# A change to a kernel

A Trainium2 kernel in raw Bass. Each change is traced through the code before it is run; then its result is given, and at the end why.

## The inputs

From the reference program:

~~~python
D_MODEL = 1024
BATCH = 1
SEQ = 256
DEPTH = 4
N_MIXERS = 3
N_GDN = (DEPTH + 2) // 3
N_SB = (DEPTH + 1) // 3
N_DSA = DEPTH // 3
D_FF = 2816
NORM_EPS = 1e-6
ROPE_THETA = 500000.0
Q_BLOCK = 128
GDN_HEADS = 8
GDN_HEAD_DIM = 128
GDN_DIM = GDN_HEADS * GDN_HEAD_DIM
GDN_CONV = 4
GDN_CHUNK = 64
GDN_IN = 4 * GDN_DIM + 2 * GDN_HEADS
SB_HEADS = 8
SB_HEAD_DIM = 128
SB_DIM = SB_HEADS * SB_HEAD_DIM
DSA_HEADS = 8
DSA_Q_RANK = 384
DSA_KV_RANK = 256
DSA_ROPE_DIM = 32
DSA_NOPE_DIM = 96
DSA_QK_DIM = DSA_ROPE_DIM + DSA_NOPE_DIM
DSA_V_DIM = 128
DSA_IDX_HEADS = 8
DSA_IDX_DIM = 64
DSA_TOPK_MAX = 256
DSA_IN = DSA_Q_RANK + DSA_KV_RANK + DSA_ROPE_DIM + DSA_IDX_DIM + DSA_IDX_HEADS
DEPTH_2 = 2
GRID_W = 64
CTX_LEN = 256
N_SUB = 3
NA_HEADS = 8
NA_HEAD_DIM = 64
NA_KH = 8
NA_KW = 16
ML_HEADS = 4
ML_HEAD_DIM = 128
ML_CHUNK = 128
ROPE_THETA_2 = 10000.0
SG_CHUNK = 128
SG_WIDTH = 2048
SG_GROUPS = 8
NA_WIDTH = NA_HEADS * NA_HEAD_DIM
ML_WIDTH = ML_HEADS * ML_HEAD_DIM
def setup_inputs(seed=0):
    out = dict(first_inputs(seed))
    for name, value in second_inputs(seed + 1).items():
        if name != "x":
            out[name + "_2"] = value
    return out
def setup_inputs(seed=0):
    import zlib
    import numpy as np
    out = dict(_drawn_inputs(seed))
    spreads = {}
    factors = {'dsa_cq_norm': 3.309,
     'dsa_ckv_norm': 8.0,
     'dsa_kidx_norm': 3.391,
     'na_rpb_2': 47.613,
     'ml_head_g_2': 8.0,
     'sg_ln_g_2': 8.0,
     'sg_ln_b_2': 40.959,
     'sg_b_s_2': 3.888}
    for name, (base, spread) in spreads.items():
        noise = np.random.default_rng([zlib.crc32(name.encode()), seed]).standard_normal(out[name].shape)
        drawn = base * np.exp(spread * noise) if base else spread * noise
        out[name] = jnp.asarray(drawn.astype(out[name].dtype))
    for name, factor in factors.items():
        out[name] = (out[name] * factor).astype(out[name].dtype)
    return out
~~~

## The kernel

This version passes the check below. Parts that the changes do not touch are left out, as marked.

~~~python
import math
import concourse.bass as bass
from concourse import mybir
from contextlib import ExitStack
FP32 = mybir.dt.float32
FP32R = mybir.dt.float32r
ALU = mybir.AluOpType
ACT = mybir.ActivationFunctionType
AX = mybir.AxisListType
P = 128
D = 1024
KD = D // P
T = 256
TT = T // P
# ... lines 15 to 112 left out
def build(nc, A, out):
# ... lines 114 to 147 left out
    xn = sb("xn", [P, TT, D])
# ... lines 149 to 204 left out
        before = load - RING
# ... lines 206 to 246 left out
    def square_act(act, at, q, k=0, src=x_sb):
# ... lines 248 to 263 left out
        nc.scalar.activation(xn[:, t, cols], src[:, t, cols], ACT.Square, scale=float(D) ** -0.5,
# ... lines 265 to 278 left out
    def scale_dve(q, src, row=False):
        t, h, cols = QUARTERS[q]
        if row:
            ins = nc.vector.scalar_tensor_tensor(out=xn[:, t, cols], in0=src[:, t, cols], scalar=rstd[:, t:t + 1],
                                                 in1=f_row[:, cols], op0=ALU.mult, op1=ALU.mult)
        else:
            ins = nc.vector.tensor_scalar(xn[:, t, cols], src[:, t, cols], rstd[:, t:t + 1], None, ALU.mult)
# ... lines 286 to 308 left out
    def norm_dve(dve, at, after, src=x_sb):
# ... lines 310 to 363 left out
    def norm_pe(pe, at, t, k=0):
        n = at["norm"] + k
        for q in (2 * t, 2 * t + 1):
            pe.wait_ge(xn_ready, NQ * n + q + 1)
            for c in range(4):
                col = (4 * (q % 2) + c) * P
                ins = nc.tensor.transpose(ps[:, 4 + q, c * P:(c + 1) * P], xn[:, t, col:col + P], ident)
            ins.then_inc(turned, 1)
    def spin(n, bank=0):
        for c in range(n):
            nc.tensor.matmul(ps[:, bank, (c % 4) * P:(c % 4 + 1) * P], ident, col(C_ONES), start=True, stop=True)
# ... lines 375 to 531 left out
    def ffn_pe(pe, at):
        f0 = NFT * at["ffn"]
        step = 2 * RING
# ... lines 535 to 595 left out
        if last_step(at) in MIXERS:
            if at["n"] >= 8:
                pe.wait_ge(x_ready, NQ * (at["update"] - 1) + 3)
            spin(14, 2)
        elif at["n"] < 8 and at["update"]:
            spin(4)
        elif at["n"] == 11:
            pe.wait_ge(x_ready, NQ * (at["update"] - 1) + 3)
            spin(14, 2)
        norm_pe(pe, at, 1)
        if at is PLACES[0]:
            rows_pe(pe)
            spin(12, 3)
        elif at["n"] < 8:
            spin(2)
        elif at["n"] == CTX_FFN:
            pe.wait_ge(x_ready, NQ * (at["update"] - 1) + 3)
            spin(20, 2)
        elif at["n"] == CTX_FFN + 1:
            pe.wait_ge(ctx_ready, 3)
            spin(24, 2)
        else:
            spin(12, 2)
# ... lines 619 to 791 left out
    def add_to_x(dve, at, done, dst, factor, row=None, signal=None):
        for q, (t, h, cols) in enumerate(QUARTERS):
            dve.wait_ge(*done[q])
            src = ps[:, q, :]
            if row is not None:
                gated = xn[:, t, cols] if signal is None else silu[:, 0:2, :].rearrange("p a b -> p (a b)")
# ... lines 798 to 858 left out
        before = (NQ - 1) * MIXERS.index(at)
# ... lines 860 to 879 left out
    g_Ti = xn[:, :, :].rearrange("p t d -> p (t d)").rearrange("p (g c) -> p g c", c=GW)
# ... lines 881 to 937 left out
    def level_part(ap, lv):
        heads = ap.rearrange("p (h c) -> p h c", c=P)
        return heads[0:HALF, :, HALF:P] if lv == LEVELS - 1 else heads
# ... lines 941 to 965 left out
    def gdn_pe(pe, at):
# ... lines 967 to 1155 left out
        def out_rows(t):
            pe.wait_ge(gdn_on, TT * j + t + 1)
            for h in range(2):
                for c in range(4):
                    ins = nc.tensor.transpose(ps[:, 4 + 2 * t + h, c * P:(c + 1) * P],
                                              xn[:, t, (4 * h + c) * P:(4 * h + c + 1) * P], ident)
# ... lines 1162 to 1284 left out
    def gdn_dve(dve, at):
# ... lines 1286 to 1288 left out
        step = dve_steps.done
# ... lines 1290 to 1302 left out
        def squares(t):
            step(dve, nc.vector.tensor_tensor(g_sq, g_tok[:, t, 0:2 * D], g_tok[:, t, 0:2 * D], ALU.mult))
            nc.vector.tensor_reduce(g_ss[:, 16 * t:16 * t + 16], g_sq.rearrange("p (c d) -> p c d", d=P), AX.X,
# ... lines 1306 to 1365 left out
        step(dve, nc.vector.scalar_tensor_tensor(out=g_g, in0=g_in, scalar=0.0, in1=g_t1, op0=ALU.max, op1=ALU.add))
# ... lines 1367 to 1379 left out
        step(dve, nc.vector.scalar_tensor_tensor(out=g_nb, in0=g_beta[:, 8:16], scalar=-1.0, in1=g_eg[:, 8:16],
                                                 op0=ALU.mult, op1=ALU.mult))
# ... lines 1382 to 1395 left out
        for hg in range(HG):
            dve.wait_ge(gdn_ops, 4 * j + hg + 1)
            nc.vector.tensor_copy(xn[:, 0, hg * GW:(hg + 1) * GW], ps[:, 2 + hg, :]).then_inc(gdn_o, 1)
        update(*SCHED[-1])
        def out_squares(t):
# ... lines 1401 to 1403 left out
            step(dve, nc.vector.tensor_tensor(g_osq, xn[:, t, :], xn[:, t, :], ALU.mult))
            nc.vector.tensor_reduce(g_oss[:, 8 * t:8 * t + 8], g_osq.rearrange("p (c d) -> p c d", d=P), AX.X, ALU.add)\
                .then_inc(gdn_ss, 1)
            dve.wait_ge(gdn_ss, 4 * j + 2 + t + 1)
        def out_gate(t):
            dve.wait_ge(gdn_rs, 4 * j + 2 + t + 1)
            step(dve, nc.vector.tensor_tensor(wide(xn[:, t, :]), wide(xn[:, t, :]),
                                              bc_last(g_oss[:, 8 * t:8 * t + 8], P), ALU.mult))
            nc.vector.tensor_tensor(xn[:, t, :], xn[:, t, :], g_z[:, t, :], ALU.mult).then_inc(gdn_on, 1)
        out_squares(0)
        for hg in range(HG):
            o = xn[:, 1, hg * GW:(hg + 1) * GW]
# ... lines 1416 to 1422 left out
        for hg in range(HG):
            o = xn[:, 1, hg * GW:(hg + 1) * GW]
# ... lines 1425 to 1898 left out
    def dsa_dve(dve, at):
        norm_copy_dve(dve, at)
        def step(ins):
            dve_steps.done(dve, ins)
# ... lines 1903 to 1966 left out
        for i in range(GH + 1):
            if i < GH:
# ... lines 1969 to 1974 left out
                nc.vector.tensor_reduce(d_nm[:, n:n + 1], s[:, 0:P], AX.X, ALU.max, negate=True)
                nc.vector.tensor_reduce(d_nm[:, n + 1:n + 2], s[:, P:SC], AX.X, ALU.max, negate=True)\
# ... lines 1977 to 1988 left out
        def step(ins):
            pool_steps.done(pool, ins)
# ... lines 1991 to 2016 left out
    m_w = [arena[:, 0:KD * MC].rearrange("p (k c) -> p k c", k=KD),
           xn[:, :, :].rearrange("p t d -> p (t d)").rearrange("p (k c) -> p k c", k=KD)]
# ... lines 2019 to 2149 left out
    def final_act(act, at):
        for t in range(TT):
            act.wait_ge(x_ready, NQ * (at["update"] - 1) + 2 * t + 2)
            nc.scalar.activation(xn[:, t, :], x_sb[:, t, :], ACT.Square, accum_out=sumsq[:, t:t + 1])\
# ... lines 2154 to 2202 left out
    def sgu_pe(pe, at):
        norm_pe(pe, at, 0)
        spin(12)
# ... lines 2206 to 2267 left out
    def squares(t):
        return xn[:, :, :].rearrange("p t d -> p (t d)")
    def sgu_dve(dve, at):
        step = dve_steps.done
# ... lines 2272 to 2277 left out
        for t in range(TT):
            step(dve, nc.vector.tensor_reduce(sg_mean[:, t:t + 1], sg_v[:, t, :], AX.X, ALU.add))
# ... lines 2280 to 2304 left out
    MH, MW = 4, P
# ... lines 2306 to 2312 left out
    e_qb = car.take(TT, MH * MW)
    e_kb = car.take(4, MH * MW)
    e_vb = car.take(4, MH, MX + 3)
    e_ob = car.take(TT, MH * MW)
    e_g = car.take(4, 16)
    e_qT = car.take(MH, T)
    e_kT = car.take(MH, T)
    e_C = car.take(2 * MH, MX + 3)
    e_o = car.take(MH, MX + 3)
    car = Carve()
    e_rm = car.take(2, MH * P)
    e_ka = car.take(2, MH * P)
# ... lines 2325 to 2329 left out
    e_sT = xn[:, :, MH * P:D]
# ... lines 2331 to 2342 left out
    e_hss = e_s[:, 488:496]
# ... lines 2344 to 2360 left out
    even_y = sem("even_y")
    ml_gates = sem("ml_gates")
    ml_exps = sem("ml_exps")
    ml_sums = sem("ml_sums")
    ml_rot = sem("ml_rot")
    ml_T = sem("ml_T")
    ml_Ts = sem("ml_Ts")
    ml_ka = sem("ml_ka")
    ml_U = sem("ml_U")
    ml_C = sem("ml_C")
    ml_R = sem("ml_R")
    ml_w = sem("ml_w")
    ml_we2 = sem("ml_we2")
    ml_on = sem("ml_on")
    ml_o = sem("ml_o")
    ml_rs = sem("ml_rs")
    EVEN_LOADS = [[14, 8, 9], [6, 7, 10], [11, 12, 13], [2, 3, 0], [1, 4, 5]]
    EVEN_AT = {q: (n, m) for n, qs in enumerate(EVEN_LOADS) for m, q in enumerate(qs)}
    def even_products():
        made = []
        def add(q, side):
            if q == 14:
                for i in range(2):
                    made.append((14, False, side, i, e_g[:, 2 * side + i, :], ACT.Copy, 1.0))
                return
            name, c = ("qa", "ka", "va", "qb", "kb", "vb", "ob")[q // 2], q % 2
            for i in range(2):
                cols = slice(c * CH, (c + 1) * CH)
                tile = 2 * side + i
                if name == "qa":
                    to = (e_qaT[:, 2 * c + i, :], ACT.Copy, float(NDH) ** -0.5)
                elif name == "ka":
                    to = (e_kaT[:, 2 * c + i, side * T:(side + 1) * T], ACT.Copy, 1.0)
                elif name == "va":
                    to = (e_va[:, tile, cols], ACT.Copy, 1.0)
                elif name == "qb":
                    to = (e_qb[:, i, cols], ACT.Copy, 1.0)
                elif name == "kb":
                    to = (e_kb[:, tile, cols], ACT.Copy, float(MW) ** -0.5)
                elif name == "vb":
                    to = (e_vb[:, tile, 2 * c:2 * c + 2, 0:MW], ACT.Copy, 1.0)
                else:
                    to = (e_ob[:, i, cols], ACT.Exp, -1.0)
                made.append((q, name in ("qa", "ka"), side, i, *to))
        for q, side in ((14, 0), (8, 0), (9, 0), (6, 0), (7, 0), (14, 1), (8, 1), (9, 1), (10, 1), (11, 1), (10, 0), (11, 0),
                        (12, 0), (13, 0), (2, 1), (3, 1), (2, 0), (3, 0), (0, 0), (1, 0), (4, 1), (5, 1), (4, 0), (5, 0)):
            add(q, side)
        made[1], made[2] = made[2], made[1]
        return made
    EVEN = even_products()
    EVEN_ENDS = [1 + max(i for i, p in enumerate(EVEN) if EVEN_AT[p[0]][0] == n) for n in range(5)]
    def even_after(*names):
        return 1 + max(i for i, p in enumerate(EVEN) if (p[0], p[2]) in names)
    GATES_0, KEYS_0, QUERIES = even_after((14, 0)), even_after((8, 0), (9, 0)), even_after((6, 0), (7, 0))
    GATES_1, KEYS_1 = even_after((14, 1)), even_after((8, 1), (9, 1))
    VALUES = even_after((10, 0), (11, 0), (10, 1), (11, 1))
    CTX_ENDS = 1 + max(i for i, p in enumerate(EVEN) if p[2])
    def even_sp(sp, at):
        final = [a for a in PLACES if a["kind"] == "final"][0]
        sp.wait_ge(x_ready, NQ * (final["update"] + 1))
        row_load(sp, PLACES[-1])
        w = A["mix_w_in_2"][0].rearrange("(k p) c -> p k c", p=P)
        for n in range(5):
            g = at["load"] + n
            wait_slot_free(sp, g)
            for m in range(3):
                q = EVEN_LOADS[n][m]
                width = CH if q < 14 else 16
                sp.dma_start(part(g, m)[:, 0:KD * width].rearrange("p (k c) -> p k c", k=KD),
                             w[:, :, q * CH:q * CH + width]).then_inc(load_done[g % RING], 16)
        w_out_sp(sp, at, 5, A["mix_w_out_2"][0])
    def even_pool(pool, at):
        norm_pool(pool, at, 0)
        norm_pool(pool, at, 1)
        rpb = A["na_rpb_2"]
        rel_rows, rel_cols = rpb.shape[2], rpb.shape[3]
        size = rpb_copies.shape[1]
        pool.dma_start(rpb_copies, rpb.rearrange("a h r c -> (a h r c)").partition_broadcast(GRID))\
            .then_inc(even_copies, 16)
        pool.wait_ge(even_copies, 16)
# ... lines 2441 to 2447 stand in the diff
                pool.wait_ge(even_m, 2 * (h - 1))
            for i in range(4):
                dst = e_bias[(i % 2) * GRID:(i % 2 + 1) * GRID, h % 2, i // 2, :].rearrange("p (a c) -> p a c", a=4)
                src = bass.AP(tensor=rpb_copies.tensor,
                              offset=(h * rel_rows + rel_rows // 2 - i) * rel_cols + rel_cols // 2,
                              ap=[[size - 1, GRID], [rel_cols, 4], [1, GRID]])
                pool.dma_start(dst, src).then_inc(even_bias[h % 2], 16)
    def even_pe(pe, at):
        norm_pe(pe, at, 0)
        spin(12)
        def product(n):
            q, is_T, side, i = EVEN[n][:4]
            load, m = EVEN_AT[q]
            if n == min(i for i, p in enumerate(EVEN) if EVEN_AT[p[0]][0] == load):
                wait_loaded(pe, at["load"] + load)
            if n >= 2:
                pe.wait_ge(even_s, n - 1)
            h = e_hx if side else hT
            width = CH if q < 14 else 16
            w = part(at["load"] + load, m)[:, 0:KD * width].rearrange("p (k c) -> p k c", k=KD)
            for k in range(KD):
                if is_T:
                    ins = nc.tensor.matmul(ps[:, n % 2, 0:T], w[:, k, i * P:(i + 1) * P], h[:, k, :],
                                           start=(k == 0), stop=(k == KD - 1))
                else:
                    ins = nc.tensor.matmul(ps[:, n % 2, 0:width], h[:, k, i * P:(i + 1) * P], w[:, k, :],
                                           start=(k == 0), stop=(k == KD - 1))
            ins.then_inc(even_ps, 1)
        def to_columns(n):
            src, t = ((e_qb, 0), (e_qb, 1), (e_kb, 0), (e_kb, 1))[n]
            pe.wait_ge(ml_rot, n + 1)
            for c in range(MH):
                ins = nc.tensor.transpose(ps[:, 4 + n, c * P:(c + 1) * P], src[:, t, c * MW:(c + 1) * MW], ident)
            ins.then_inc(ml_T, 1)
        def gate_sums():
            pe.wait_ge(ml_gates, 2)
            lf = e_lf.rearrange("p (s d h) -> p s d h", s=4, d=2)
            b = ps[:, 2, 0:32].rearrange("p (s d h) -> p s d h", s=4, d=2)
            for d in range(2):
                nc.tensor.matmul(b[:, :, d, :], col(C_UPPER if d == 0 else C_FROM), lf[:, :, d, :], start=True, stop=True)
            nc.tensor.matmul(ps[:, 2, 32:64], col(C_ONES), e_lf, start=True, stop=True)
            for s in range(4):
                ins = nc.tensor.matmul(ps[0:8, 2, 64 + s:65 + s], e_lf[:, 8 * s:8 * s + 8], col(C_ONES, 1),
                                       start=True, stop=True)
            ins.then_inc(ml_sums, 1)
        def gate_rows():
            pe.wait_ge(ml_gates, 3)
            for s in range(4):
                ins = nc.tensor.transpose(ps[0:8, 3, s * P:(s + 1) * P], e_we[:, 8 * s:8 * s + 8], ident)
            ins.then_inc(ml_sums, 1)
        def gate_maxima():
            pe.wait_ge(ml_gates, 4)
            nc.tensor.matmul(ps[:, 2, 128:160], consts[0:8, C_ONES:C_ONES + P], e_md, start=True, stop=True)\
                .then_inc(ml_sums, 1)
        def update(s, d):
            n = 2 * s + d
            pe.wait_ge(ml_ka, n + 1)
            if n == 0:
                pe.wait_ge(ml_Ts, 4)
                pe.wait_ge(even_s, VALUES)
            else:
                pe.wait_ge(ml_C, n)
            for h in range(MH):
                ins = nc.tensor.matmul(ps[:, 4 + h // 2, (h % 2) * MX:(h % 2 + 1) * MX], e_ka[:, n % 2, h * P:(h + 1) * P],
                                       e_vb[:, TILE[d][s], h, 0:MX], start=True, stop=True)
            ins.then_inc(ml_U, 1)
        def weigh(n):
            s, d = 2 + n // 2, n % 2
            tile = TILE[d][s]
            q = [e_qT[:, h, tile * P:(tile + 1) * P] for h in range(MH)]
            if n:
                pe.wait_ge(ml_on, n)
            pe.wait_ge(ml_C, 2 * (s - 1) + d + 1)
            for h in range(MH):
                r = e_r[:, 8 * s + 4 * d + h:8 * s + 4 * d + h + 1]
                nc.tensor.matmul(ps[:, 2, h * P:(h + 1) * P], r.to_broadcast([P, P]), ident, start=True, stop=True)
                nc.tensor.matmul(ps[:, 3, h * P:(h + 1) * P], q[h], e_kT[:, h, tile * P:(tile + 1) * P],
                                 start=True, stop=True)
                ins = nc.tensor.matmul(ps[:, 6 + h // 2, (h % 2) * MX:(h % 2 + 1) * MX], q[h],
                                       e_C[:, 4 * d + h, 0:MX], start=True, stop=True)
            ins.then_inc(ml_R, 1)
        def turn_weights(n):
            pe.wait_ge(ml_w, 2 * n + 2)
            for h in range(MH):
                ins = nc.tensor.transpose(ps[:, 2, h * P:(h + 1) * P], e_rm[:, n % 2, h * P:(h + 1) * P], ident)
            ins.then_inc(ml_R, 1)
        def weighted(n):
            tile = TILE[n % 2][2 + n // 2]
            pe.wait_ge(ml_we2, 2 * n + 2)
            pe.wait_ge(ml_o, n + 1)
            for h in range(MH):
                ins = nc.tensor.matmul(ps[:, 6 + h // 2, (h % 2) * MX:(h % 2 + 1) * MX],
                                       e_sT[:, n % 2, h * P:(h + 1) * P], e_vb[:, tile, h, 0:MX], start=True, stop=True)
            ins.then_inc(ml_R, 1)
        for n in range(len(EVEN)):
            if n == GATES_1 - 2:
                pe.wait_ge(hT_ready, h_before(at) + TT + NQ)
            if n == 0:
                wait_h(pe, at, 0)
            if n == 2:
                norm_pe(pe, at, 1)
                gate_pe(pe, at)
                wait_h(pe, at, 1)
            product(n)
            if n == KEYS_0 + 1:
                gate_wait_pe(pe, at)
                for t in range(TT):
                    norm_pe(pe, at, t, 1)
            if n == 14:
                to_columns(0)
                to_columns(1)
            if n == 15:
                gate_sums()
            if n == 16:
                to_columns(2)
                to_columns(3)
            if n == 17:
                gate_rows()
            if n == 19:
                gate_maxima()
            if 24 <= n < 28:
                update(*divmod(n - 24, 2))
            if n in (32, 36):
                update(2, n // 36)
            if n in (28, 32, 36, 40):
                weigh((n - 28) // 4)
            if n in (30, 34, 38, 42):
                turn_weights((n - 30) // 4)
            if n in (31, 35, 39, 43):
                weighted((n - 31) // 4)
        units = 2 * NH
        def unit(u):
            h, t = divmod(u, 2)
            return h, t, slice((h % 2) * NDH, (h % 2 + 1) * NDH)
        def scores(u):
            h, t, rows = unit(u)
            if u >= 3:
                pe.wait_ge(even_e, u - 2)
            nc.tensor.matmul(ps[:, u % 3, :], e_qaT[rows, h // 2, t * P:(t + 1) * P], e_kaT[rows, h // 2, :],
                             start=True, stop=True).then_inc(even_z, 1)
        def turn_unit(v):
            pe.wait_ge(even_p, v + 1)
            if v >= 2:
                pe.wait_ge(even_pts, v - 1)
            for c in range(4):
                ins = nc.tensor.transpose(ps[:, 3 + v % 2, c * P:(c + 1) * P], e_p[:, v % 2, c * P:(c + 1) * P], ident)
            ins.then_inc(even_pt, 1)
        def attend(v):
            h, t, rows = unit(v)
            pe.wait_ge(even_pts, v + 1)
            if v >= 2:
                pe.wait_ge(even_y, v - 1)
            else:
                pe.wait_ge(ml_on, 4)
            for c in range(4):
                ins = nc.tensor.matmul(ps[rows, 5 + v % 2, 0:P], e_va[:, c, h * NDH:(h + 1) * NDH],
                                       e_pT[:, v % 2, c * P:(c + 1) * P], start=(c == 0), stop=(c == 3))
            ins.then_inc(even_o, 1)
        def turn_out(t):
            pe.wait_ge(ml_on, 4 + t + 1)
            if t:
                pe.wait_ge(mix_in_ready, mix_in_before(at) + 2)
            for h in range(MH):
                ins = nc.tensor.transpose(ps[:, 7, h * P:(h + 1) * P], xn[:, t, h * P:(h + 1) * P], ident)
            ins.then_inc(ml_T, 1)
        pe.wait_ge(even_s, len(EVEN))
        for i in range(units + 3):
# ... lines 2615 to 2628 stand in the diff
        table("natural_log_exp_and_others")
        norm_act(act, at, 0)
        quarter_modulate_act(act, at, 1, amp[:, 1, :], mod_cols(0, 3, 0), hT)
        def to_columns(n):
            act.wait_ge(ml_T, n + 1)
            nc.scalar.activation((e_qT if n < 2 else e_kT)[:, :, (n % 2) * P:(n % 2 + 1) * P],
                                 ps[:, 4 + n, :].rearrange("p (h c) -> p h c", c=P), ACT.Copy).then_inc(ml_Ts, 1)
        def weights(n):
            d = n % 2
            act.wait_ge(ml_w, 2 * n + 1)
            nc.scalar.activation(e_wi[:, 4 * d:4 * d + 4], e_wi[:, 4 * d:4 * d + 4], ACT.Exp)
            nc.scalar.activation(e_em[:, 4 * d:4 * d + 4], e_em[:, 4 * d:4 * d + 4], ACT.Exp, scale=-1.0)
            nc.scalar.activation(e_rm[:, d, :], e_rm[:, d, :], ACT.Exp).then_inc(ml_we2, 1)
        def turned_weights(n):
            act.wait_ge(ml_R, 3 * n + 2)
            nc.scalar.activation(e_sT[:, n % 2, :], ps[:, 2, :], ACT.Copy).then_inc(ml_we2, 1)
        for n, (q, _, _, _, dst, func, factor) in enumerate(EVEN):
            if n == 2:
                quarter_modulate_act(act, at, 3, amp[:, 1, :], mod_cols(0, 3, 0), hT)
                gate_act(act, at)
            if n == 4:
                norm_act(act, at, 1, src=x_ctx)
            width = CH if q < 14 else 16
            act.wait_ge(even_ps, n + 1)
            src = ps[:, n % 2, 0:width]
            if len(dst.shape) == 3:
                src = src.rearrange("p (h c) -> p h c", h=2)
            nc.scalar.activation(dst, src, func, scale=factor).then_inc(even_s, 1)
            if n == 13:
                act.wait_ge(ml_gates, 1)
                act_steps.done(act, nc.scalar.activation(e_gl, e_ga, ACT.Abs))
                act_steps.done(act, nc.scalar.activation(e_gl, e_gl, ACT.Exp, scale=-1.0))
                nc.scalar.activation(e_gl, e_gl, ACT.Ln, bias=1.0).then_inc(ml_exps, 1)
            if n in (15, 17):
                to_columns(n - 15)
                to_columns(n - 14)
            if n == 21:
                act.wait_ge(ml_gates, 5)
                nc.scalar.activation(e_ap[:, 0:24], e_ap[:, 0:24], ACT.Exp)
                nc.scalar.activation(e_at[:, 0:24], e_at[:, 0:24], ACT.Exp).then_inc(ml_exps, 1)
            if n in (28, 32, 36, 40):
                weights((n - 28) // 4)
            if n in (30, 34, 38, 42):
                turned_weights((n - 30) // 4)
        units = 2 * NH
        for u in range(units + 4):
            if u < units:
                act.wait_ge(even_m, u + 1)
                if u >= 2:
                    act.wait_ge(even_pt, u - 1)
                nc.scalar.activation(e_p[:, u % 2, :], ps[:, u % 3, :], ACT.Exp, bias=e_nm[:, u % 2:u % 2 + 1],
                                     accum_out=e_sum[:, u % 2:u % 2 + 1]).then_inc(even_e, 1)
            if 2 <= u <= units + 1:
                v = u - 2
                act.wait_ge(even_pt, v + 1)
                if v >= 2:
                    act.wait_ge(even_o, v - 1)
                nc.scalar.activation(e_pT[:, v % 2, :], ps[:, 3 + v % 2, :], ACT.Copy).then_inc(even_pts, 1)
            if u >= 4:
                v = u - 4
                h, t = divmod(v, 2)
                rows = slice((h % 2) * NDH, (h % 2 + 1) * NDH)
                act.wait_ge(even_o, v + 1)
                nc.scalar.activation(hT[rows, h // 2, t * P:(t + 1) * P], ps[rows, 5 + v % 2, 0:P], ACT.Copy)\
                    .then_inc(even_y, 1)
    def even_dve(dve, at):
        step = dve_steps.done
        norm_dve(dve, at, lambda t: modulate_dve(dve, at, 2 * t, amp[:, 1, :], mod_cols(0, 3, 0), dst=hT))
        ctx_norm_dve(dve, at, amp[:, 7, :], mod_cols(0, 3, 1), e_hx)
        step(dve, nc.vector.memset(e_vb[:, :, :, MW:MX], 1.0))
        dve.wait_ge(rows_loaded, ROWS_DMAS)
        dve.wait_ge(even_s, GATES_1)
        nc.vector.tensor_tensor(e_ga.rearrange("p (t c) -> p t c", t=4), e_g, bc_mid(e_gb[:, :], 4),
                                ALU.add).then_inc(ml_gates, 1)
        def turn_pairs(n):
            src, t = ((e_qb, 0), (e_qb, 1), (e_kb, 0), (e_kb, 1))[n]
            v = src[:, t, :].rearrange("p (h c two) -> p h c two", h=MH, two=2)
            def fin(ins):
                ins.then_inc(ml_rot, 1)
                dve.wait_ge(ml_rot, n + 1)
# ... lines 2709 to 2714 left out
        step(dve, nc.vector.scalar_tensor_tensor(out=e_gl, in0=e_ga, scalar=0.0, in1=e_gl,
                                                 op0=ALU.min, op1=ALU.subtract))
        gi, gf = (v.rearrange("p (t h d g) -> p t h d g", t=4, h=MH, d=2) for v in (e_ga, e_gl))
# ... lines 2718 to 2724 left out
        ins.then_inc(ml_gates, 1)
# ... lines 2726 to 2731 left out
        step(dve, nc.vector.tensor_copy(e_ber, ps[0:8, 2, 64:68]))
        nc.vector.tensor_tensor(e_we, e_be, e_r, ALU.add).then_inc(ml_gates, 1)
        dve.wait_ge(ml_sums, 2)
        step(dve, nc.vector.tensor_reduce(e_wmax, ps[0:8, 3, :].rearrange("p (s c) -> p s c", c=P), AX.X, ALU.max))
        step(dve, nc.vector.memset(e_m, 0.0))
        for s in range(3):
            nxt = e_m[:, s + 1:s + 2]
            step(dve, nc.vector.tensor_tensor(nxt, e_ber[:, s:s + 1], e_m[:, s:s + 1], ALU.add))
            step(dve, nc.vector.tensor_tensor(nxt, nxt, e_wmax[:, s:s + 1], ALU.max))
        nc.vector.tensor_tensor(e_md.rearrange("p (s c) -> p s c", c=8), consts[0:8, None, C_IDENT:C_IDENT + 8].to_broadcast([8, 4, 8]),
                                e_m[:, :, None].to_broadcast([8, 4, 8]), ALU.mult).then_inc(ml_gates, 1)
        dve.wait_ge(ml_sums, 3)
        step(dve, nc.vector.tensor_copy(e_mb, ps[:, 2, 128:160]))
        step(dve, nc.vector.tensor_tensor(e_t[:, 0:24], e_be[:, 0:24], e_mb[:, 0:24], ALU.add))
        step(dve, nc.vector.tensor_tensor(e_ap[:, 0:24], e_t[:, 0:24], e_mb[:, 8:32], ALU.subtract))
        nc.vector.tensor_tensor(e_at[:, 0:24], e_we[:, 0:24], e_mb[:, 8:32], ALU.subtract).then_inc(ml_gates, 1)
        dve.wait_ge(ml_exps, 2)
        def heads(ap, w=P):
            return ap.rearrange("p (h c) -> p h c", c=w)
        def two_banks(bank):
            return ps[:, bank:bank + 2, 0:2 * MX].rearrange("p b (h c) -> p b h c", c=MX)
        def pairs(ap):
            return ap.rearrange("p (b h) c -> p b h c", b=2)
        def bc4(cols_ap):
            return cols_ap.rearrange("p (b h) -> p b h", b=2)[:, :, :, None].to_broadcast([P, 2, 2, MX])
        def update(s, d):
            n = 2 * s + d
            c = slice(8 * s + 4 * d, 8 * s + 4 * d + 4)
            if n:
                dve.wait_ge(ml_U, n)
            nc.vector.tensor_tensor(heads(e_ka[:, n % 2, :]), heads(e_kb[:, TILE[d][s], :]), bc_last(e_at[:, c], P),
                                    ALU.mult)\
                .then_inc(ml_ka, 1)
            state = e_C[:, 4 * d:4 * d + 4, 0:MX]
            if s:
                step(dve, nc.vector.tensor_tensor(state, state, bc_last(e_ap[:, c], MX), ALU.mult))
            dve.wait_ge(ml_U, n + 1)
            if s:
                ins = nc.vector.tensor_tensor(pairs(state), pairs(state), two_banks(4), ALU.add)
            else:
                ins = nc.vector.tensor_copy(pairs(state), two_banks(4))
            ins.then_inc(ml_C, 1)
            dve.wait_ge(ml_C, n + 1)
        for s in range(4):
            for d in range(2):
                if s < 2:
                    update(s, d)
                    continue
                n, tile = 2 * (s - 2) + d, TILE[d][s]
                c, c4 = slice(8 * s + 4 * d, 8 * s + 4 * d + 4), slice(4 * d, 4 * d + 4)
                rm = e_rm[:, d, :]
                mask = col(C_CNEG) if d == 0 else col(C_EARLIER)
                dve.wait_ge(ml_R, 3 * n + 1)
                step(dve, nc.vector.tensor_tensor(heads(rm), heads(ps[:, 2, :]), bc_mid(mask, MH), ALU.add))
                step(dve, nc.vector.tensor_reduce(e_mx[:, c4], heads(rm), AX.X, ALU.max))
                step(dve, nc.vector.tensor_tensor(e_mx[:, c4], e_mx[:, c4], e_mb[:, c], ALU.max))
                step(dve, nc.vector.tensor_tensor(e_wi[:, c4], e_mb[:, c], e_mx[:, c4], ALU.subtract))
                step(dve, nc.vector.tensor_tensor(e_em[:, c4], e_b[:, c], e_mx[:, c4], ALU.add))
                nc.vector.tensor_tensor(heads(rm), heads(rm), bc_last(e_mx[:, c4], P), ALU.subtract)\
                    .then_inc(ml_w, 1)
                dve.wait_ge(ml_we2, 2 * n + 1)
                nc.vector.tensor_tensor(rm, rm, ps[:, 3, :], ALU.mult).then_inc(ml_w, 1)
                o = pairs(e_o[:, :, 0:MX])
                nc.vector.tensor_tensor(o, two_banks(6), bc4(e_wi[:, c4]), ALU.mult).then_inc(ml_o, 1)
                dve.wait_ge(ml_R, 3 * n + 3)
                step(dve, nc.vector.tensor_tensor(o, o, two_banks(6), ALU.add))
                den, raw = e_den[:, c4], e_o[:, :, MW]
                step(dve, nc.vector.tensor_scalar(den, raw, -1.0, None, ALU.mult))
                step(dve, nc.vector.tensor_tensor(den, den, raw, ALU.max))
                step(dve, nc.vector.tensor_tensor(den, den, e_em[:, c4], ALU.max))
                step(dve, nc.vector.reciprocal(den, den))
                h_t = heads(xn[:, tile, 0:MH * P])
                if s == 2:
                    ins = nc.vector.tensor_tensor(h_t, e_o[:, :, 0:MW], bc_last(den, MW), ALU.mult)
                else:
                    step(dve, nc.vector.tensor_tensor(e_o[:, :, 0:MW], e_o[:, :, 0:MW], bc_last(den, MW), ALU.mult))
                    ins = nc.vector.tensor_tensor(h_t, h_t, e_o[:, :, 0:MW], ALU.add)
                ins.then_inc(ml_on, 1)
                dve.wait_ge(ml_on, n + 1)
                if s == 2:
# ... lines 2812 to 2826 stand in the diff
            step(dve, nc.vector.tensor_tensor(heads(v), heads(v), bc_last(e_hss[:, 4 * t:4 * t + 4], P), ALU.mult))
            nc.vector.tensor_tensor(v, v, e_ob[:, t, :], ALU.mult).then_inc(ml_on, 1)
        def readout_columns(t):
            dve.wait_ge(ml_T, 4 + t + 1)
            for k in range(2):
                gains = cols_T[:, 0, 98 + 2 * k:100 + 2 * k]
                nc.vector.tensor_tensor(hT[:, 4 + 2 * k:6 + 2 * k, t * P:(t + 1) * P],
                                        heads(ps[:, 7, k * T:(k + 1) * T]), bc_last(gains, P), ALU.mult)\
                    .then_inc(mix_in_ready, 1)
        units = 2 * NH
        window = col(C_WINDOW, 2 * T).rearrange("p (t k) -> p t k", t=TT)
        for u in range(units + 1):
            if u < units:
                h, t = divmod(u, 2)
                two, three = u % 2, u % 3
                if t == 0:
                    dve.wait_ge(even_bias[h % 2], 64 * (h // 2 + 1))
                    step(dve, nc.vector.tensor_tensor(e_bias[:, h % 2, :, :], e_bias[:, h % 2, :, :], window, ALU.add))
                dve.wait_ge(even_z, u + 1)
                step(dve, nc.vector.tensor_tensor(ps[:, three, 0:T], ps[:, three, 0:T], e_bias[:, h % 2, t, :],
                                                  ALU.add))
                nc.vector.tensor_reduce(e_nm[:, two:two + 1], ps[:, three, :], AX.X, ALU.max,
                                        negate=True).then_inc(even_m, 1)
            if u >= 1:
                v = u - 1
                r = e_rec[:, v % 2:v % 2 + 1]
# ... lines 2853 to 2867 stand in the diff
        sgu_sp(sp, at)
        sgu_weights_sp(sp, at, range(RING, 6))
        w_out_sp(sp, at, 6, A["sg_w_out_2"][0], tiles=SGT)
    SP = {"ffn": ffn_sp, "gdn": gdn_sp_, "sb": sb_sp, "dsa": dsa_sp, "even": even_sp,
          "sgu": sgu_all_sp, "final": final_sp}
    ACTS = {"ffn": ffn_act, "gdn": gdn_act, "sb": sb_act, "dsa": dsa_act, "even": even_act,
            "sgu": sgu_act, "final": final_act}
    DVES = {"ffn": ffn_dve, "gdn": gdn_dve, "sb": sb_dve, "dsa": dsa_dve, "even": even_dve,
            "sgu": sgu_dve, "final": final_dve}
    PES = {"ffn": ffn_pe, "gdn": gdn_pe, "sb": sb_pe, "dsa": dsa_pe, "even": even_pe,
           "sgu": sgu_pe, "final": nothing}
    POOLS = {"ffn": ffn_pool, "gdn": gdn_pool, "sb": norm_pool, "dsa": dsa_pool,
             "even": even_pool, "sgu": sgu_pool, "final": final_pool}
    with nc.Block() as block:
        @block.sync
        def _(sp):
            sp.dma_start(consts[:, :], A["consts"]).then_inc(consts_loaded, 16)
            sp.dma_start(x_sb[:, :, :], A["x"][0].rearrange("(t p) d -> p t d", p=P)).then_inc(x_loaded, 16)
            row_load(sp, PLACES[0])
            ffn_load(sp, PLACES[0], 0)
            rows_sp(sp)
            for at in STEPS:
                SP[at["kind"]](sp, at)
            sp.wait_ge(out_done, 16 * TT)
        @block.scalar
        def _(act):
            for at in STEPS:
                ACTS[at["kind"]](act, at)
        @block.vector
        def _(dve):
            for at in STEPS:
                DVES[at["kind"]](dve, at)
        @block.gpsimd
        def _(pool):
            pool.wait_ge(consts_loaded, 16)
            for at in STEPS:
                POOLS[at["kind"]](pool, at)
        @block.tensor
        def _(pe):
            pe.wait_ge(consts_loaded, 16)
            for at in STEPS:
                PES[at["kind"]](pe, at)
    ctx.close()
def kernel(**inputs):
    import numpy as _np
    import concourse.bacc as _bacc
    from concourse import mybir as _mybir
    from concourse.bass_utils import run_bass_kernel_spmd as _run
    nc = _bacc.Bacc("TRN2", target_bir_lowering=False, num_devices=1)
    arrays, A = {}, {}
    given = {name: inputs[name] for name in INPUTS}
    given["consts"] = constants(_np)
    for name, a in given.items():
        a = _np.ascontiguousarray(a)
        arrays[f"in_{name}"] = a
        A[name] = nc.dram_tensor(f"in_{name}", a.shape, _mybir.dt.from_np(a.dtype), kind="ExternalInput").ap()
    out = nc.dram_tensor("out_x", (1, T, D), FP32, kind="ExternalOutput").ap()
    build(nc, A, out)
    r = _run(nc, [arrays], core_ids=[0])
    return r.results[0]["out_x"]
~~~

## The check

Each version is built for the chip and then run in the instruction-level simulator with its race detector on. The run must end, and the outputs must be finite and agree with the reference within bounds. A version can fail by a data race, a semaphore race, a deadlock, NaN or inf, wrong values, a read of memory that it has not written, or a refusal by the build. The simulator fills memory that was never written with NaN and refuses most reads of bytes that still belong to an earlier tile.

## Change 1, to the kernel above

~~~diff
--- before.py
+++ after.py
@@ -2441,7 +2441,7 @@
         for h in range(NH):
             if h == 0:
                 pool.wait_ge(even_ps, CTX_ENDS)
-            if h == 2:
+            if h == 4:
                 pool.wait_ge(ml_gates, 6)
                 inv_sqrt(pool, e_hss, e_hss, 1.0 / MW, EPS).then_inc(ml_rs, 1)
             if h >= 2:
@@ -2615,14 +2615,18 @@
             if i == 0:
                 scores(0)
                 scores(1)
+                pe.wait_ge(ml_on, 4)
+                spin(6, 2)
             if 1 <= i <= units:
                 turn_unit(i - 1)
             if i + 2 < units:
                 scores(i + 2)
+            if i == 1:
+                spin(6, 4)
             if i >= 3:
                 attend(i - 3)
-            if i in (8, 11):
-                turn_out(i // 11)
+            if i in (10, 13):
+                turn_out(i // 13)
         pe.wait_ge(even_y, units)
         w_out_pe(pe, at, 5, hT)
     def even_act(act, at):
@@ -2812,15 +2816,14 @@
                     update(s, d)
         step(dve, nc.vector.tensor_scalar(e_ob, e_ob, 1.0, None, ALU.add))
         step(dve, nc.vector.reciprocal(e_ob, e_ob))
-        def readout_squares():
-            h_all = xn[:, :, 0:MH * P]
-            sq = xn[:, :, MH * P:D]
-            step(dve, nc.vector.tensor_tensor(sq, h_all, h_all, ALU.mult))
-            for t in range(TT):
-                ins = nc.vector.tensor_reduce(e_hss[:, 4 * t:4 * t + 4], heads(sq[:, t, :]), AX.X, ALU.add)
-                if t == 0:
-                    step(dve, ins)
-            ins.then_inc(ml_gates, 1)
+        def readout_squares(t):
+            sq = xn[:, t, MH * P:D]
+            step(dve, nc.vector.tensor_tensor(sq, xn[:, t, 0:MH * P], xn[:, t, 0:MH * P], ALU.mult))
+            ins = nc.vector.tensor_reduce(e_hss[:, 4 * t:4 * t + 4], heads(sq), AX.X, ALU.add)
+            if t:
+                ins.then_inc(ml_gates, 1)
+            else:
+                step(dve, ins)
         def readout(t):
             dve.wait_ge(ml_rs, 1)
             v = xn[:, t, 0:MH * P]
@@ -2853,15 +2856,12 @@
                 dve.wait_ge(even_e, v + 1)
                 step(dve, nc.vector.reciprocal(r, e_sum[:, v % 2:v % 2 + 1]))
                 nc.vector.tensor_scalar(e_p[:, v % 2, :], e_p[:, v % 2, :], r, None, ALU.mult).then_inc(even_p, 1)
-            if u == 1:
-                readout_squares()
-            if u == 4:
-                readout(0)
-                readout(1)
-            if u == 9:
-                readout_columns(0)
-            if u == 12:
-                readout_columns(1)
+            if u in (3, 5):
+                readout_squares(u // 5)
+            if u in (7, 8):
+                readout(u // 8)
+            if u in (11, 14):
+                readout_columns(u // 14)
         add_to_x(dve, at, w_out_done(dve, at), x_sb, 1.0, gate_row)
     def sgu_all_sp(sp, at):
         sgu_weights_sp(sp, at, range(RING))
~~~

### Trace

1. Hunks in order.
 - `even_pool`: the wait `ml_gates, 6` and `inv_sqrt` on `e_hss` (incrementing `ml_rs`) move from h = 2 to h = 4.
 - `even_pe`: at i = 0, `pe.wait_ge(ml_on, 4)` and `spin(6, 2)` (bank 2) go between `scores(1)` and `scores(2)`. At i = 1, `spin(6, 4)` (bank 4) follows `scores(3)`. `turn_out(0/1)` (bank 7, `ml_T`) moves from i = 8, 11 to 10, 13.
 - `even_dve`: `readout_squares` is split per t (`xn`, `e_hss`, `ml_gates`).
 - DVE loop: squares at u = 3, 5; readout at u = 7, 8; columns at u = 11, 14.

2. Index arithmetic. `NH` is 8, so `units` is 16 and DVE runs u = 0..16. `u // 5` gives 0, 1 for 3, 5. `u // 8` gives 0, 1 for 7, 8. `u // 14` gives 0, 1 for 11, 14. On PE, `i // 13` gives 0, 1 for 10, 13, within i = 0..18. Each helper runs once per t, in order.

3. Does `ml_gates` still reach 6 exactly once, after both reductions? Earlier increments are `e_ga` (1), `ins.then_inc` (2), `e_we` (3), `e_md` (4), `e_at` (5). `readout_squares(0)` takes `step(dve, ins)` and does not touch it; `readout_squares(1)` adds the sixth. The reduction for t = 0 was stepped before it, so the Pool's wait covers all 8 columns of `e_hss`. The product `sq` is stepped before each reduce reads it, which meets the Trainium skill's VectorE warning that DRAIN does not make a same-engine read-after-write safe.

4. Can Pool and DVE block each other? Pool: h = 2 waits `even_m` 2, h = 3 waits 4, and both then issue DMAs. h = 4 waits `ml_gates` 6 and then `even_m` 6. DVE: u = 4 needs bias h = 2, and u = 6 needs h = 3, available after `even_m` 4 (u = 3). The sixth gate increment comes at the end of u = 5, before any need for h = 4. Readout at u = 7 waits `ml_rs` 1; Pool gives that after `ml_gates` 6, before even waiting for `even_m`. At u = 8 the DVE waits `even_bias[0]` for 64·3 = 192; Pool needs `even_m` 6, which was reached at u = 5. No cycle. Leaving the gate at h = 2 would have stopped DVE at u = 4, so the Pool move belongs with the DVE move.

5. Can the new PE wait for `ml_on` 4 hang? Its fourth increment is DVE's s = 3, d = 1 result, which needs `weighted(3)`, issued in the product loop at n = 43. `EVEN` has 24 pairs of products, 48, so all of that was issued before the unit loop. Nothing between there and `ml_on` 4 on DVE needs `even_z` or `even_p`. The wait only delays `scores(2)`, needed by DVE at u = 2. It clears.

6. Does `spin(6, 2)` hit a live bank 2? DVE reads bank 2 for `rm` and ACT reads it in `turned_weights(3)`. PE waited for `ml_we2` 8 in `weighted(3)`, and `ml_on` 4 puts all the DVE reads behind. The next user is `scores(2)`, bank 2 % 3 = 2, on the same engine; the Trainium skill's tensor engine page has matmuls start and complete in program order. DVE first touches bank 2 after `even_z` 3, carried by `scores(2)`, and that matmul writes all 512 columns with `start=True`. Spin values cannot survive.

7. Could the spin and the score matmul be two row tiles in one bank, which the PSUM page warns of? The spin uses all 128 rows of the array. `scores(2)` has h = 1, rows 64..127, so it shares row groups with the spin and is not an independent tile beside it. `scores(0)` and `scores(1)` went to banks 0 and 1. The half-array product is not left running beside another write to bank 2.

8. Does `spin(6, 4)` hit a live bank 4? Uses before include ACT's query turn (PE waited `ml_Ts` 4), then `update` results read by DVE through `two_banks(4)`. The last update is `ml_C` 6; `weigh(3)` waits 2·(3−1)+1+1 = 6. At i = 1, `turn_unit(0)` writes bank 3 + 0 = 3, and ACT may be reading bank 3, not 4. Bank 4 gets its first transposes in `turn_unit(1)` at i = 2, after the spin, and ACT reads it after `even_pt` 2. Attend uses banks 5 and 6. Nobody else is on bank 4. The spin operands are `ident` and `C_ONES`, constants waited for at the head of the PE stream.

9. First late transpose, i = 10. Before it PE needs `even_p` 10 (DVE u = 10), `even_e` 10 for `scores(12)`, and for `attend(7)` `even_pts` 8 and `even_y` 6, both from ACT u = 9. `turn_out(0)` waits `ml_on` 5, made at DVE u = 7. DVE waits `ml_T` 4+0+1 = 5 at the end of u = 11; to get there it needs `even_z` 12 (`scores(11)`, i = 9) and `even_e` 11, from ACT u = 10, which needs `even_m` 11 and `even_pt` 9 (i = 9). PE i = 10 needs nothing later than DVE u = 10. It closes.

10. Second, i = 13: PE needs `even_p` 13 (u = 13), `even_e` 13, `even_y` 9 (ACT u = 12), `ml_on` 6 (u = 8) and `mix_in_ready` +2, made by both multiplications at u = 11. DVE at u = 14 waits `ml_T` 6; it needs `even_z` 15 (i = 12) and `even_e` 14, whose ACT trip u = 13 waits `even_pt` 12 (i = 12). No loop. Bank 7 is rewritten only after both reads of the first half.

11. Is the longer life of `xn` and bank 7 safe? `sq` is `xn[:, t, 512:1024]`, the same bytes as `e_sT`; its last PE read is `weighted(3)`, and DVE waited `ml_R` 12 for it. The h half is held until i = 13; DVE's own later use of `xn` in `add_to_x` comes after `w_out_done`. The body of `w_out_pe` is left out, but it starts after `even_y` 16, which needs `even_m` 16 from DVE u = 15, later than `readout_columns(1)` at u = 14. So bank 7 reads and the `hT` chunks 4..7 are done by then.

12. `e_hss` and `e_ob` live longer (to u = 8 rather than 4). Do the window buffers overwrite them? Their carving is partly left out. In the prior order, `e_ob` was already read at u = 4, after both `e_p` halves and both bias slots had been written, so those buffers are distinct from it; for `e_hss` the small per-unit scalars had likewise been written for both parities. Apart from `readout_squares(1)` and Pool's `inv_sqrt`, which write `e_hss` on purpose, no printed line writes either at u = 5..8.

13. Weighing: no fault found. The riskiest new access is `spin(6, 2)` into a bank that DVE and ACT had just been reading; `pe.wait_ge(ml_on, 4)`, with the earlier `ml_we2` 8 wait, closes it. The remaining doubt is the left-out carving and output projection. The forecast is that the version passes.

Verdict before the run: it passes the check (chance of passing: 91 in 100).

### Result

The version passed the check. It also gave the right result on a Trainium2 chip.

## Why change 1 passed

A near version deadlocked:

~~~text
DeadlockException: Deadlock detected!
simulate(): machine quiescent with 8 timeline(s) still parked — deadlock:
  Core 0: DVE waits for PL, PL waits for DVE.
  The program has branches, so an instruction said to be still to come may never run.
  Core 0: DVE is stuck at I-12282 (TensorTensor, kernel.py:2847): even_bias_0 (Sem230) is 64 and must be >= 128. PL I-14493 (DMACopy, kernel.py:2454) would add 16, but comes 2 instructions after I-14489, where PL is stuck; 11 more instructions would add to it.
[cut]
~~~

From that version to this one:

~~~diff
--- before.py
+++ after.py
@@ -2442,5 +2442,5 @@
             if h == 0:
                 pool.wait_ge(even_ps, CTX_ENDS)
-            if h == 2:
+            if h == 4:
                 pool.wait_ge(ml_gates, 6)
                 inv_sqrt(pool, e_hss, e_hss, 1.0 / MW, EPS).then_inc(ml_rs, 1)
~~~

The riskiest point is the ring between Pool and DVE. The sixth `ml_gates` increment now comes from `readout_squares(1)`, which DVE runs at the end of u = 5. Before that, at u = 4 (h = 2, t = 0), DVE waits `even_bias[h % 2]` for 64·(2 // 2 + 1) = 128.

The near version keeps `if h == 2:` in front of `pool.wait_ge(ml_gates, 6)`. Pool then stops before the four bias loads of h = 2, and DVE stops at the start of u = 4, one trip before u = 5, whose end would have given the sixth increment. The message shows this: `even_bias_0` is 64 and must be >= 128, and the next DMACopy comes 2 instructions after I-14489, where PL is stuck. It does not print what I-14489 waits for; the printed lines make it the `ml_gates` wait. The 12 outstanding additions are the loads of h = 2, 4 and 6.

With `if h == 4:`, Pool issues the loads of h = 2 and h = 3 on `even_m` 2 and 4 alone. DVE passes u = 4 and u = 5 and brings `ml_gates` to 6. The loads of h = 4 are first needed at u = 8, and `ml_rs` at u = 7. The deciding rule comes from the code: each engine runs its stream in order, so a wait must not stand before an increment that its own producer needs first.

The trace in hindsight. The forecast was right. Step 4 decided it: it walked Pool against DVE and said that a gate left at h = 2 "would have stopped DVE at u = 4", which is the near version's run.

Step 5 has one false clause: "The wait only delays `scores(2)`". `pe.wait_ge(ml_on, 4)` stands in PE's one stream, so `spin(6, 2)`, `turn_unit(0)` and all later PE work stand behind it too. That is harmless, since DVE reaches `ml_on` 4 before its unit loop.

Steps 11 and 12 rested partly on left-out lines: the body of `w_out_pe` and some of the carving. Step 12 argued from the earlier order's passing. The passing run settles both doubts for this build.

To carry over. When work that gives a semaphore's last increment moves to a later loop trip, find every engine waiting for it and check that what stands behind that wait is not needed by the producer on an earlier trip.
